# A change to a kernel

A Trainium2 kernel in raw Bass. Each change is traced through the code before it is run; then its result is given, and at the end why.

## The inputs

From the reference program:

~~~python
D_MODEL = 1024
BATCH = 1
SEQ = 512
DEPTH = 2
N_MIXERS = 4
DN_ALPHA = (2.0 * DEPTH) ** 0.25
DN_BETA = (8.0 * DEPTH) ** -0.25
LN_EPS = 1e-5
GDN_HEADS = 8
GDN_DK = D_MODEL // GDN_HEADS
GDN_DV = D_MODEL // GDN_HEADS
GDN_CONV = 4
GDN_CHUNK = 64
RET_HEADS = 4
RET_DK = D_MODEL // RET_HEADS
RET_DV = 2 * D_MODEL // RET_HEADS
RET_CHUNK = 128
RET_ROPE_BASE = 10000.0
GMLP_CHUNK = 128
GMLP_WIDTH = 2 * D_MODEL
GMLP_GROUPS = 8
SB_HEADS = 16
SB_DH = D_MODEL // SB_HEADS
SB_BLOCK = 128
FFN_HIDDEN = ((8 * D_MODEL // 3 + 255) // 256) * 256
FFN_CONV = 3
F32 = jnp.float32
DEPTH_2 = 1
HG_HEADS = 4
HG_HD = 128
HG_WIDTH = HG_HEADS * HG_HD
HG_CHUNK = 64
NSA_HEADS = 8
NSA_KV_HEADS = 2
NSA_HD = 64
NSA_GROUP = NSA_HEADS // NSA_KV_HEADS
NSA_WIDTH = NSA_HEADS * NSA_HD
NSA_KV_WIDTH = NSA_KV_HEADS * NSA_HD
N_BRANCH = 3
CMP_BLOCK = 32
CMP_STRIDE = 16
CMP_HIDDEN = 256
SLC_BLOCK = 64
SLC_TOPK = 16
SLC_Q_CHUNK = 64
WIN = 512
WIN_Q_BLOCK = 128
ROPE_DIM = NSA_HD // 4
def setup_inputs(seed=0):
    out = dict(first_inputs(seed))
    for name, value in second_inputs(seed + 1).items():
        if name != "x":
            out[name + "_2"] = value
    return out
def setup_inputs(seed=0):
    import zlib
    import numpy as np
    out = dict(_drawn_inputs(seed))
    spreads = {}
    factors = {'cond_b': 8.0,
     'ada_b': 4.429,
     'ffn_conv_b': 8.0,
     'gdn_norm_w': 8.0,
     'norm1_g_2': 6.833,
     'hg_norm_g_2': 22.073,
     'q_norm_g_2': 93.804,
     'k_norm_g_2': 30.593,
     'pe_cmp_2': 200.0,
     'norm2_g_2': 20.198,
     'conv_b_2': 20.775}
    for name, (base, spread) in spreads.items():
        noise = np.random.default_rng([zlib.crc32(name.encode()), seed]).standard_normal(out[name].shape)
        drawn = base * np.exp(spread * noise) if base else spread * noise
        out[name] = __import__('jax').numpy.asarray(drawn.astype(out[name].dtype))
    for name, factor in factors.items():
        out[name] = (out[name] * factor).astype(out[name].dtype)
    return out
~~~

## The kernel

This version passes the check below. Parts that the changes do not touch are left out, as marked.

~~~python
from contextlib import ExitStack
import numpy as np
import concourse.bass as bass
from concourse import mybir
ACT = mybir.ActivationFunctionType
ALU = mybir.AluOpType
F32 = mybir.dt.float32
I32 = mybir.dt.int32
AX = mybir.AxisListType.X
P = 128
D = 1024
T = 512
KC = D // P
# ... lines 14 to 19 left out
FC = FF // P
GH = 8
# ... lines 22 to 24 left out
CB, CS = 32, 16
NCMP = (T - CB) // CS + 1
NEG = -1e30
MAGIC = 1.5 * 2.0 ** 23
SLOTS = 3
SLOT = 4096
# ... lines 31 to 33 left out
        self.n, self.plan, self.engine = 0, plan, engine
    def tick(self, *name):
        self.n += 1
        if name:
            self.plan[(self.engine, *name)] = self.n
        return 1
    def mark(self, *name):
        self.plan[(self.engine, *name)] = self.n
# ... lines 42 to 72 left out
def program(nc, dr, out, plan):
    loads = load_order()
    load_at = {key: n for n, key in enumerate(loads)}
    with ExitStack() as ctx:
        def sb(name, shape, dt=F32):
            return ctx.enter_context(nc.sbuf_tensor(name, shape, dt))
        def sem(name):
            return ctx.enter_context(nc.semaphore(name))
        B = [ctx.enter_context(nc.psum_tensor(f"bank{i}", [P, 512], F32)) for i in range(8)]
        B4 = [b[:, :].rearrange("p (i c) -> p i c", c=P) for b in B]
        pe_done, act_done, dve_done, pool_done = (sem(n) for n in ("pe_done", "act_done", "dve_done", "pool_done"))
        ring_full = [sem(f"ring_full{s}") for s in range(SLOTS)]
# ... lines 85 to 90 stand in the diff
        nsa_tables_in = sem("nsa_tables_in")
        stored = sem("stored")
        PE, AC, DV, PO = (Steps(plan, e) for e in ("pe", "act", "dve", "pool"))
        DONE = {"pe": pe_done, "act": act_done, "dve": dve_done, "pool": pool_done}
        def at(*name):
            return plan.get(name, 1)
        ring = sb("ring", [P, SLOTS, SLOT])
        XT = sb("XT", [P, KC, T])
        HT = sb("HT", [P, KC, T])
        arena = sb("arena", [P, 26000])
        ident = sb("ident", [P, P])
        maskL = sb("maskL", [P, 7, P])
        maskU = sb("maskU", [P, 7, P])
        causal = sb("causal", [P, 4, P])
        ones = sb("ones", [P, 4, P])
        sel = sb("sel", [P, GH, P])
        mod = sb("mod", [P, 3, 48])
        mod1 = sb("mod1", [P, 3, 48])
        ada_b = sb("ada_b", [P, 3, 48])
        lnp = sb("lnp", [P, 6, KC, 2])
        ffc = sb("ffc", [P, 3, FC, 2, 4])
        gconv = sb("gconv", [P, 3 * GH, 4])
        gvec = sb("gvec", [P, 16])
        cvec = sb("cvec", [P, 3, KC])
        evec = sb("evec", [P, 2, KC])
        wab = sb("wab", [P, KC, 64])
        small = sb("small", [P, 64])
        rqk = sb("rqk", [P, 16])
        comb_v = sb("comb_v", [P, 4, KC])
        def region(offset, *shape):
            size = int(np.prod(shape))
            v = arena[:, offset:offset + size]
            if len(shape) == 2:
                v = v.rearrange("p (a b) -> p a b", b=shape[1])
            if len(shape) == 3:
                v = v.rearrange("p (a b c) -> p a b c", b=shape[1], c=shape[2])
            return v
# ... lines 128 to 131 left out
        def begin(eng, me, stage):
            n = stages.index(stage) if stage in stages else (stages.append(stage) or len(stages) - 1)
            if n and eng is not None:
                for other, steps in (("pe", PE), ("act", AC), ("dve", DV), ("pool", PO)):
                    v = plan.get((other, "end", stages[n - 1]), 0)
                    if v:
                        eng.wait_ge(DONE[other], v)
        def slot_of(pe, key):
            n = load_at[key]
            pe.wait_ge(ring_full[n % SLOTS], 16 * (n // SLOTS + 1))
            return ring[:, n % SLOTS, :]
        def units(pe, key, kc=KC, width=P):
            v = slot_of(pe, key)
            n = min(SLOT // (kc * width), 4)
            return v[:, 0:n * kc * width].rearrange("p (u k n) -> p u k n", u=n, k=kc)
        def used(key):
            PE.mark("used", load_at[key])
        ada_acc = [region(20480 + n * T, 4, P) for n in range(2)]
# ... lines 150 to 157 left out
        def pe_ada_sums(pe, i, b):
            for g in range(4):
                pe.wait_ge(dve_done, at("dve", "ada", i, 4 * b + g))
                acc = acc_of(i, 4 * b + g).rearrange("p u c -> p (u c)")
                last = nc.tensor.matmul(ada_bank(b)[32 * g:32 * g + 32, :], ones[:, 0, 0:32], acc, start=True, stop=True)
            last.then_inc(pe_done, PE.tick("ada_sums", i, b))
        def act_ada_rows(act, i, b):
            act.wait_ge(pe_done, at("pe", "ada_sums", i, b))
            nc.scalar.activation(ada_rows(b), ada_bank(b)[:, :], ACT.Copy).then_inc(act_done, AC.tick("ada_rows", i, b))
# ... lines 167 to 171 left out
        def dve_ada_columns(dve, i, b):
            dve.wait_ge(pe_done, at("pe", "ada_columns", i, b))
            for g in range(4):
                c = 16 * b + 4 * g
                nc.vector.tensor_tensor(mod[:, i, c:c + 4], B4[7][:, :, 32 * g], ada_b[:, i, c:c + 4], ALU.add).then_inc(dve_done, DV.tick())
            dve.wait_ge(dve_done, DV.n)
            c = 16 * b
            nc.vector.tensor_scalar(mod1[:, i, c:c + 16], mod[:, i, c:c + 16], 1.0, None, ALU.add).then_inc(dve_done, DV.tick("mod", i, c + 16))
        def pe_ada(pe, i, l):
            pe.wait_ge(dve_done, at("dve", "ada", i, l))
            for u in range(4):
                c = 64 + 48 * i + 4 * l + u
# ... lines 184 to 217 stand in the diff
            if k0 == 0:
                dve.wait_ge(ring_full[n % SLOTS], 16 * (n // SLOTS + 1))
                if i and l >= LATE:
                    dve.wait_ge(pe_done, at("pe", "ada_columns", i, (l - LATE) // 4))
                elif i == 1 and l < 2:
                    dve.wait_ge(pe_done, at("pe", "ada", 0, 10 + l))
# ... lines 224 to 230 stand in the diff
                if k == 0:
                    ins = nc.vector.tensor_scalar(acc, w[:, :, 0, :], evec[:, e, 0:1], None, ALU.mult)
                else:
                    dve.wait_ge(dve_done, ada_step[0])
                    ins = nc.vector.scalar_tensor_tensor(out=acc, in0=w[:, :, k, :], scalar=evec[:, e, k:k + 1], in1=acc,
                                                         op0=ALU.mult, op1=ALU.add)
                ins.then_inc(dve_done, DV.tick("ada", i, l))
# ... lines 238 to 244 left out
        def pe_residual(pe, tag, key_of, kc, src, per_load, has_mean, has_squares=True):
            begin(pe, "pe", tag)
            for n in range(KC):
                w = units(pe, key_of(n // per_load), kc)
                bank = B[n % 2]
# ... lines 250 to 257 left out
        def pe_sums(pe, tag, last_chunk, has_mean, has_squares):
# ... lines 259 to 267 left out
            if has_squares:
                pe.wait_ge(act_done, at("act", tag, "square", KC - 1))
                nc.tensor.matmul(B[3][:, :], ones[:, 1, :], squares[(KC - 1) % 2], start=False, stop=True)\
                    .then_inc(pe_done, PE.tick(tag, "sums", KC - 1))
# ... lines 272 to 440 left out
        def down_weights(dve, i, p):
# ... lines 442 to 444 left out
            def first():
# ... lines 446 to 579 left out
        def dve_layer_norm(dve, tag, stats, which, i, sc, sh, scaled):
# ... lines 581 to 591 left out
            def wide(v, part):
# ... lines 593 to 665 left out
        def pool_layer_norm(pool, tag, after="modulated"):
# ... lines 667 to 722 left out
        def dve_weights(dve, i, j):
# ... lines 724 to 729 left out
            def first():
# ... lines 731 to 756 left out
        def dve_up(dve, i):
# ... lines 758 to 791 left out
            def ada(j, half):
# ... lines 793 to 800 left out
            for j in range(FC + 1):
                if j < FC:
                    Bg, Bx = up_bank(j), B[2 + j % 2]
                    first, second = dve_weights(dve, i, min(j + 1, FC - 1))
# ... lines 805 to 844 left out
        def act_up(act, i):
# ... lines 846 to 863 left out
            for j in range(FC + 1):
# ... lines 865 to 872 left out
                if j:
                    act.wait_ge(dve_done, at("dve", tag, "conv", j - 1))
                    nc.scalar.activation(ffn_y[:, (j - 1) % 2, :], ffn_y[:, (j - 1) % 2, :], ACT.Silu).then_inc(act_done, AC.tick(tag, "gate", j - 1))
            AC.mark("end", tag)
        def dve_mod(dve, i, c0, c1, l):
            dve.wait_ge(pe_done, at("pe", "ada", i, l))
            nc.vector.tensor_tensor(mod[:, i, c0:c1], B[7][:, 64 + 48 * i + c0:64 + 48 * i + c1], ada_b[:, i, c0:c1], ALU.add)\
                .then_inc(dve_done, DV.tick())
            dve.wait_ge(dve_done, DV.n)
            nc.vector.tensor_scalar(mod1[:, i, c0:c1], mod[:, i, c0:c1], 1.0, None, ALU.add).then_inc(dve_done, DV.tick("mod", i, c1))
# ... lines 883 to 900 left out
        def pe_dense4(pe, key, n0, n1):
            h = key[1]
            w = units(pe, key)
            for n in range(n0, n1):
                u, k = n // KC, n % KC
                if k == 0:
                    if u >= 2:
                        pe.wait_ge(dve_done, at("dve", "gdn", "conv", h, u - 2))
                    elif h and u == 0:
                        pe.wait_ge(dve_done, at("dve", "gdn", "conv", h - 1, 2))
                    elif h and u == 1:
                        pe.wait_ge(act_done, at("act", "gdn", "z", h - 1))
                last = nc.tensor.matmul(B[u % 2][:, :], w[:, u, k, :], HT[:, k, :], start=(k == 0), stop=(k == KC - 1))
                if k == KC - 1:
                    last.then_inc(pe_done, PE.tick("gdn", "proj", h, u))
# ... lines 916 to 924 stand in the diff
            pe.wait_ge(act_done, at("act", "gdn", "rows"))
            pe.wait_ge(dve_done, at("dve", "gdn", "rows"))
            for i in range(NT):
                last = nc.tensor.transpose(B4[3][:, i, :], ROWS[:, i * P:(i + 1) * P], ident[:, :])
            last.then_inc(pe_done, PE.tick("gdn", "cols"))
# ... lines 930 to 947 stand in the diff
            def kk(h):
                pe.wait_ge(dve_done, at("dve", "gdn", "khat", h))
                for i in range(NT):
                    last = nc.tensor.matmul(B4[6][:, i, :], G["ks4"][:, i, :], G["ks4"][:, i, :], start=True, stop=True)
                last.then_inc(pe_done, PE.tick("gdn", "kk", h))
            def lower(h):
                pe.wait_ge(dve_done, at("dve", "gdn", "L", h))
                for i in range(NT):
                    last = nc.tensor.transpose(B4[4][:, i, :], G["L4"][:, i, :], ident[:, :])
# ... lines 957 to 971 left out
            def vtok(h):
# ... lines 973 to 977 left out
                for i in range(NT):
                    last = nc.tensor.transpose(B4[3][:, i, :], G["vs4"][:, i, :], ident[:, :])
                last.then_inc(pe_done, PE.tick("gdn", "vtok", h))
            def osum(h):
# ... lines 982 to 988 stand in the diff
            lower(0)
            qk(0)
            ktok(0)
            for h in range(GH):
                more = h + 1 < GH
                def fill(n0, n1):
                    if more:
                        pe_dense4(pe, ("gdn", h + 1), 8 + n0, 8 + n1)
# ... lines 997 to 999 left out
                for l in range(1, 7):
# ... lines 1001 to 1021 left out
                    for i in range(NT):
                        last = nc.tensor.matmul(B4[4][:, i, :], G["Tm4"][:, i, :], G["E4"][:, i, :], start=True, stop=True)
# ... lines 1024 to 1027 left out
                    if l < 6 and more:
                        pe.wait_ge(dve_done, at("dve", "gdn", "inv", h, l))
                        for i in range(NT):
                            last = nc.tensor.transpose(B4[6][:, i, :], G["E4"][:, i, :], ident[:, :])
# ... lines 1032 to 1038 stand in the diff
                    pe.wait_ge(act_done, at("act", "gdn", "ln", h + 1))
                for i in range(NT):
                    last = nc.tensor.matmul(B4[2][:, i, :], G["E4"][:, i, :], G["vb4"][:, i, :], start=True, stop=True)
                last.then_inc(pe_done, PE.tick("gdn", "U", h))
                for i in range(NT):
                    last = nc.tensor.matmul(B4[3][:, i, :], G["kb4"][:, i, :], G["E4"][:, i, :], start=True, stop=True)
# ... lines 1045 to 1076 left out
        def act_gdn(act):
# ... lines 1078 to 1094 left out
            def raw(h):
                act.wait_ge(pe_done, at("pe", "gdn", "gcb", h))
                if h:
                    act.wait_ge(pool_done, at("pool", "gdn", "qe", h - 1))
                    act.wait_ge(dve_done, at("dve", "gdn", "QK", h - 1))
                else:
                    act.wait_ge(dve_done, at("dve", "gdn", "columns"))
                nc.scalar.activation(G["eg"], B[3][:, :], ACT.Copy)
                for i in range(NT):
                    nc.scalar.activation(G["dp4"][:, i, :], B4[3][:, i, :], ACT.Relu, bias=COLS[:, i, 8 + h:9 + h])
                    last = nc.scalar.activation(G["dn4"][:, i, :], B4[3][:, i, :], ACT.Relu, scale=-1.0, bias=COLS[:, i, h:h + 1])
                last.then_inc(act_done, AC.tick("gdn", "raw", h))
            def decays(h):
                act.wait_ge(act_done, at("act", "gdn", "raw", h))
                nc.scalar.activation(G["dp"], G["dp"], ACT.Exp, scale=-1.0).then_inc(act_done, AC.tick("gdn", "dp", h))
                nc.scalar.activation(G["dn"], G["dn"], ACT.Exp, scale=-1.0).then_inc(act_done, AC.tick("gdn", "dn", h))
                nc.scalar.activation(G["eg"], G["eg"], ACT.Exp).then_inc(act_done, AC.tick("gdn", "eg", h))
            def silu(h, u):
# ... lines 1113 to 1117 left out
                nc.scalar.activation(G[("qs", "ks", "vs")[u]], G[("cq", "ck", "cv")[u]], ACT.Silu).then_inc(act_done, AC.tick("gdn", "silu", h, u))
            def square(h, u):
                act.wait_ge(act_done, at("act", "gdn", "silu", h, u))
                if h:
                    act.wait_ge(pe_done, at("pe", "gdn", "sums", h - 1, u))
                nc.scalar.activation(G[("s1", "s2")[u]], G[("qs", "ks")[u]], ACT.Square).then_inc(act_done, AC.tick("gdn", "sq", h, u))
            def roots(h):
# ... lines 1125 to 1127 left out
                act.wait_ge(pe_done, at("pe", "gdn", "sums", h, 1))
                nc.scalar.activation(G["r2"], B[2][:, :], ACT.Ln, bias=gvec[:, 5:6]).then_inc(act_done, AC.tick())
                act.wait_ge(act_done, AC.n)
                nc.scalar.activation(G["r2"], G["r2"], ACT.Exp, scale=-0.5).then_inc(act_done, AC.tick("gdn", "rk", h))
                act.wait_ge(pe_done, at("pe", "gdn", "sums", h, 0))
                nc.scalar.activation(G["r1"], B[3][:, :], ACT.Ln, scale=float(P), bias=rqk[:, 0:1]).then_inc(act_done, AC.tick("gdn", "ln", h))
                act.wait_ge(act_done, AC.n)
                nc.scalar.activation(G["r1"], G["r1"], ACT.Exp, scale=-0.5).then_inc(act_done, AC.tick("gdn", "rq", h))
            def gate(h):
# ... lines 1137 to 1139 left out
                nc.scalar.activation(G["zs"], B[1][:, :], ACT.Silu).then_inc(act_done, AC.tick("gdn", "z", h))
            def lower(h):
                act.wait_ge(pe_done, at("pe", "gdn", "LT", h))
                nc.scalar.activation(G["LT"], B[4][:, :], ACT.Copy).then_inc(act_done, AC.tick("gdn", "LT", h))
            def oroot(h):
# ... lines 1145 to 1148 left out
                nc.scalar.activation(G["ro"], B[3][:, :], ACT.Ln, bias=gvec[:, 5:6]).then_inc(act_done, AC.tick("gdn", "oln", h))
                act.wait_ge(act_done, AC.n)
                nc.scalar.activation(G["ro"], G["ro"], ACT.Exp, scale=-0.5).then_inc(act_done, AC.tick("gdn", "ro", h))
# ... lines 1152 to 1161 stand in the diff
            decays(0)
            lower(0)
            for h in range(GH):
# ... lines 1165 to 1182 left out
                nc.scalar.activation(G["U"], B[2][:, :], ACT.Copy).then_inc(act_done, AC.tick("gdn", "U", h))
                act.wait_ge(pe_done, at("pe", "gdn", "W", h))
                nc.scalar.activation(G["W"], B[3][:, :], ACT.Copy).then_inc(act_done, AC.tick("gdn", "W", h))
# ... lines 1186 to 1190 left out
                nc.scalar.activation(OT_g[:, h, :], B[3][:, :], ACT.Copy, scale=gvec[:, 0:1]).then_inc(act_done, AC.tick("gdn", "oc", h))
# ... lines 1192 to 1195 left out
        def dve_conv4(dve, h, u, j0=0, j1=4):
# ... lines 1197 to 1201 left out
            for j in range(j0, j1):
                tap = gconv[:, u * GH + h, 3 - j:4 - j]
# ... lines 1204 to 1208 left out
                                                         op0=ALU.mult, op1=ALU.add)
                ins.then_inc(dve_done, DV.tick("gdn", "conv", h, u))
# ... lines 1211 to 1232 stand in the diff
            nc.vector.tensor_scalar(small[0:GH, 41:42], small[0:GH, 40:41], -1.0, None, ALU.mult).then_inc(dve_done, DV.tick())
            nc.vector.tensor_tensor(G["s1"][0:GH, :], G["s1"][0:GH, :], G["s2"][0:GH, :], ALU.add).then_inc(dve_done, DV.tick())
            dve.wait_ge(dve_done, DV.n)
            nc.vector.tensor_scalar(G["s1"][0:GH, :], G["s1"][0:GH, :], small[0:GH, 41:42], None, ALU.mult).then_inc(dve_done, DV.tick())
# ... lines 1237 to 1247 left out
            nc.vector.tensor_copy(COLS[:, :, :], B4[3]).then_inc(dve_done, DV.tick())
            dve.wait_ge(pe_done, at("pe", "gdn", "eglb"))
            nc.vector.tensor_copy(small[:, 8:40], B[4][:, 0:32]).then_inc(dve_done, DV.tick("gdn", "eglb"))
            dve.wait_ge(dve_done, DV.n)
            nc.vector.tensor_tensor(COLS[:, :, 40:48], COLS[:, :, 32:40], COLS[:, :, 64:72], ALU.mult).then_inc(dve_done, DV.tick())
            nc.vector.tensor_scalar(COLS[:, :, 8:16], COLS[:, :, 0:8], -1.0, None, ALU.mult).then_inc(dve_done, DV.tick("gdn", "columns"))
# ... lines 1254 to 1270 left out
            def d_first(h, part):
                if part == 0:
                    dve.wait_ge(dve_done, at("dve", "gdn", "L", h))
                    nc.vector.tensor_tensor(G["D4"], G["L4"], level(maskL, 0), ALU.mult).then_inc(dve_done, DV.tick("gdn", "LD0", h))
# ... lines 1275 to 1277 left out
            def e_first(h):
                dve.wait_ge(act_done, at("act", "gdn", "LT", h))
                nc.vector.tensor_tensor(G["E4"], G["LT4"], level(maskU, 0), ALU.mult).then_inc(dve_done, DV.tick())
# ... lines 1281 to 1291 left out
                dve.wait_ge(dve_done, at("dve", "gdn", "gated", h))
                nc.vector.tensor_tensor(OT_g[:, h, :], OT_g[:, h, :], G["ro"], ALU.mult).then_inc(dve_done, DV.tick("gdn", "out", h))
# ... lines 1294 to 1299 stand in the diff
            inner(0)
            for h in range(GH):
                bg, el = COLS[:, :, 40 + h:41 + h], COLS[:, :, 96 + h:97 + h]
                more = h + 1 < GH
                def tokens(i):
                    if i == 0:
                        dve.wait_ge(pe_done, at("pe", "gdn", "ktok", h))
                    nc.vector.tensor_scalar(G["kb4"][:, i, :], B4[2][:, i, :], bg[:, i, :], None, ALU.mult)
                    nc.vector.tensor_scalar(G["kd4"][:, i, :], B4[2][:, i, :], el[:, i, :], None, ALU.mult)\
                        .then_inc(dve_done, DV.tick("gdn", "tokens", h, i))
                for l in range(1, 7):
                    dve.wait_ge(pe_done, at("pe", "gdn", "LD", h, l))
                    nc.vector.tensor_tensor(G["Tm4"], B4[5], level(maskL, l), ALU.mult).then_inc(dve_done, DV.tick("gdn", "Tm", h, l))
# ... lines 1313 to 1357 left out
                            nc.vector.tensor_copy(gdn_S[:, 0, :], B[5][:, 0:P]).then_inc(dve_done, DV.tick("gdn", "S", h, 0))
# ... lines 1359 to 1409 left out
        def ret_places(kind, h, a):
            Z = ret_banks(kind, h)
# ... lines 1412 to 1414 left out
            row, next_row = B[Z + 2 * a], B[Z + 2 * a + 1]
# ... lines 1416 to 1434 left out
        def pe_out(pe, p, name, fresh=True):
            A11, A12, A21, A22 = out_quarters(p)
            Bg, Bx = out_banks[p]
            if name == "M1":
# ... lines 1439 to 1443 left out
                out_, w, x, first = Bg[:, 0:TH], A11, OT_r[:, 0:8, 0:TH], True
            elif name == "M5":
# ... lines 1446 to 1450 left out
                out_, w, x, first = Bg[:, TH:T], out_S1[p % 2], out_T1, True
            elif name == "M2":
                pe.wait_ge(act_done, at("act", "ret_out", "m1", p))
                out_, w, x, first = Bg[:, 0:TH], A12, OT_r[:, 8:16, 0:TH], False
            elif name == "M7":
# ... lines 1456 to 1459 left out
                out_, w, x, first = Bx[:, 0:TH], A21, out_T3, True
            elif name == "M4":
                pe.wait_ge(dve_done, at("dve", "ret_out", "T4", 1))
                pe.wait_ge(act_done, at("act", "ret_out", "m7", p))
                out_, w, x, first = Bx[:, 0:TH], A22, out_T4, False
            elif name == "M6":
                pe.wait_ge(dve_done, at("dve", "ret_out", "T2", 1))
                pe.wait_ge(dve_done, at("dve", "ret_out", "S2", p))
                out_, w, x, first = Bx[:, TH:T], A11, out_T2, True
            else:
                pe.wait_ge(dve_done, at("dve", "ret_out", "S4", p))
                pe.wait_ge(dve_done, at("dve", "ret_out", "t", p))
                out_, w, x, first = Bg[:, TH:T], A12, OT_r[:, 8:16, TH:T], False
# ... lines 1473 to 1631 left out
        def pe_ret(pe):
# ... lines 1633 to 1713 left out
            for h in range(RH):
                X = 4 - 4 * (h % 2)
# ... lines 1716 to 1742 left out
        def dve_ret(dve):
# ... lines 1744 to 1784 left out
            def rope(h):
                X = 4 - 4 * (h % 2)
# ... lines 1787 to 1797 left out
            def centred(h):
                X = 4 - 4 * (h % 2)
# ... lines 1800 to 1832 left out
            for h in range(RH):
                X = 4 - 4 * (h % 2)
# ... lines 1835 to 1901 left out
        def act_keep_ret(act, name, kind, h, a, before):
# ... lines 1903 to 1905 left out
            src, dst = (ret_places(kind, h, a)[0], ret_m1[a]) if name == "M1" else (ret_places(kind, h, a)[1], ret_m7[a])
# ... lines 1907 to 1909 left out
        def act_ret(act):
# ... lines 1911 to 1927 left out
            for h in range(RH):
                X, Y = 4 - 4 * (h % 2), 4 * (h % 2)
# ... lines 1930 to 1965 left out
        NX = region(o, 8, T); o += 8 * T
        HI = region(o, NT, T); o += NT * T
# ... lines 1968 to 1976 left out
        AHEAD = 3 * KC
        HG_SLOTS = 18
        FILL_TO = [96, 132, 168, KC * len(UNITS)]
        def fill_to(h, s):
            first = FILL_TO[h - 1] if h else AHEAD
# ... lines 1982 to 1984 left out
        def pe_fill(pe, steps, n):
            for step in range(steps[0], n):
                c, k = step // KC, step % KC
                kind, x = UNITS[c]
                bank = B[6 + c % 2]
# ... lines 1990 to 2009 left out
        def act_units(act, units_out, n):
            for c in range(units_out[0], n):
                kind, x = UNITS[c]
                bank = B[6 + c % 2]
# ... lines 2014 to 2021 left out
                else:
                    dst = HI[:, x, :] if kind == "i" else NX[:, x + 4 * (kind == "c"), :]
# ... lines 2024 to 2290 left out
        XP = region(0, 2, CB, 2 * NCMP)
# ... lines 2292 to 2305 left out
        SCALE = ND ** -0.5
# ... lines 2307 to 2444 left out
        def dve_nsa(dve):
# ... lines 2446 to 2449 left out
            def blocks_of(kv):
                for g in range(NG):
                    for a in range(2):
                        tok = NX[half(g), 4 + kv, a * CS:a * CS + NCMP * CS].rearrange("p (n l) -> p l n", l=CS)
                        dst = XP[half(g), kv, a * CS:(a + 1) * CS, g * NCMP:(g + 1) * NCMP]
# ... lines 2455 to 2476 left out
            def front(n):
# ... lines 2478 to 2491 left out
                else:
                    for g in range(NG):
                        S, c = B[SB[n % 2][g]], 2 * (n % 2) + g
                        nc.vector.tensor_tensor_reduce(out=S[:, 0:(i + 1) * P], in0=S[:, 0:(i + 1) * P], in1=tri[:, (3 - i) * P:4 * P],
                                                       scale=-SCALE, scalar=3e38, op0=ALU.add, op1=ALU.min,
# ... lines 2497 to 2533 left out
        def dve_o(dve, r):
# ... lines 2535 to 2537 left out
            nc.vector.tensor_copy(HT[half(1), 4 + r, :], B[5][half(1), :]).then_inc(dve_done, DV.tick("nsa", "o", r))
# ... lines 2539 to 2544 left out
        lbl = sb("lbl", [P, 2, HH])
        def load(name, dst, landed):
# ... lines 2547 to 2572 stand in the diff
            pe_residual(pe, "gdn_out", lambda l: ("gdn_out", l), KC, lambda k: OT_g[:, k, :], 4, True)
            begin(None, None, "norm0"); PE.mark("end", "norm0")
            pe_up(pe, 0)
            pe_down(pe, 0, True)
            begin(None, None, "norm1"); PE.mark("end", "norm1")
            pe_ret(pe)
            pe_ret_out(pe)
            begin(None, None, "norm2"); PE.mark("end", "norm2")
# ... lines 2581 to 2592 left out
        def _(sp):
            issued = list(range(len(loads)))
            for i in range(2):
                n = load_at[("ada", i + 1, 1)]
                issued[n:n + 2] = [load_at[("up", i, 2)], n]
# ... lines 2598 to 2607 stand in the diff
                    if loads[n - SLOTS][0] == "down":
                        sp.wait_ge(dve_done, at("dve", "used", n - SLOTS))
                src = dr["w"][key[0]]
                for x in key[1:]:
                    src = src[x]
# ... lines 2613 to 2628 stand in the diff
            act_residual(act, "gdn_out")
            act_layer_norm(act, "norm0", "gdn_out", up_hooks(act, 0))
# ... lines 2631 to 2640 left out
            nc.scalar.activation(small[:, 4:8], lbl[:, 0, :], ACT.Exp).then_inc(act_done, AC.tick())
            nc.scalar.activation(small[:, 8:12], lbl[:, 1, :], ACT.Exp).then_inc(act_done, AC.tick("bounds"))
# ... lines 2643 to 2648 left out
            for n in ORDER:
                act.wait_ge(dve_done, at("dve", "down2", "res", n))
                act.dma_start(out[:, n, :], XT[:, n, :]).then_inc(stored, 16)
# ... lines 2652 to 2673 stand in the diff
            dve.wait_ge(dve_done, DV.n)
            nc.vector.tensor_tensor(lbl[:, 0, :], lbl[:, 0, :], small[:, 48:52], ALU.subtract).then_inc(dve_done, DV.tick())
            nc.vector.tensor_tensor(lbl[:, 1, :], lbl[:, 1, :], small[:, 48:52], ALU.subtract).then_inc(dve_done, DV.tick())
# ... lines 2677 to 2692 left out
            dve_up(dve, 2)
            dve_down(dve, 2, 40, 2, False, False)
# ... lines 2695 to 2701 stand in the diff
            pool_layer_norm(pool, "norm0")
            PO.mark("end", "up0")
# ... lines 2704 to 2714 left out
            for s in ("mix_out", "norm5", "up2", "down2"):
                PO.mark("end", s)
# ... lines 2717 to 2723 stand in the diff
    c, m = i[:, None], i[None, :]
    low = np.stack([(c // (2 * s) == m // (2 * s)) & (c % (2 * s) >= s) & (m % (2 * s) < s) for s in LEVELS], 1).astype(f)
    upp = np.stack([(c // (2 * s) == m // (2 * s)) & (m % (2 * s) >= s) & (c % (2 * s) < s) for s in LEVELS], 1).astype(f)
    t = {"ident": np.eye(P, dtype=f), "maskL": low, "maskU": upp}
    t["causal"] = np.stack([(c > m).astype(f), (c <= m).astype(f), np.where(m > c, f(NEG), f(0)), ((c // 8 == m // 8) & (c <= m)).astype(f)], 1)
    t["ones"] = np.stack([np.full((P, P), v, f) for v in (1.0, 1 / D, 1 / 512, 1 / P)], 1)
    t["sel"] = np.repeat(np.eye(GH, dtype=f)[:, :, None], P, 2)
# ... lines 2731 to 2739 left out
    last = np.arange(NCMP) * CS + CB - 1
# ... lines 2741 to 2759 left out
def rows(w):
# ... lines 2761 to 2764 left out
def layout(x):
    f = np.float32
    t = tables()
    A = {}
# ... lines 2769 to 2833 left out
def kernel(**inputs):
    import concourse.bacc as bacc
    from concourse.bass_utils import run_bass_kernel_spmd
    A, W = layout({k: np.asarray(v) for k, v in inputs.items()})
# ... lines 2838 to 2840 left out
    for _ in range(2):
        nc = bacc.Bacc("TRN2", target_bir_lowering=False, num_devices=1)
        ap = {k: nc.dram_tensor(k, v.shape, mybir.dt.from_np(v.dtype), kind="ExternalInput").ap() for k, v in arrays.items()}
        dr = {k: ap[f"in_{k}"] for k in A}
# ... lines 2845 to 2850 left out
~~~

## The check

Each version is built for the chip and then run in the instruction-level simulator with its race detector on. The run must end, and the outputs must be finite and agree with the reference within bounds. A version can fail by a data race, a semaphore race, a deadlock, NaN or inf, wrong values, a read of memory that it has not written, or a refusal by the build. The simulator fills memory that was never written with NaN and refuses most reads of bytes that still belong to an earlier tile.

## Change 1, to the kernel above

~~~diff
--- before.py
+++ after.py
@@ -85,6 +85,7 @@
         vectors_in = sem("vectors_in")
         x_in = sem("x_in")
         gdn_in = sem("gdn_in")
+        masks_in = sem("masks_in")
         late_in = sem("late_in")
         first_ada_in = [sem(f"first_ada_in{l}") for l in range(1, 4)]
         ret_tables_in = sem("ret_tables_in")
@@ -184,34 +185,103 @@
                 last = nc.tensor.matmul(B[7][:, c:c + 1], ada_acc[l % 2][:, u, :], ones[:, 0, 0:1], start=True, stop=True)
             last.then_inc(pe_done, PE.tick("ada", i, l))
         first_ada = [region(SLOT * n, SLOT) for n in range(3)]
-        first_acc = {0: ada_acc[0], 2: ada_acc[1], 3: region(3 * SLOT, 4, P)}
-        def pe_first_ada(pe):
-            pe.wait_ge(first_ada_in[0], 16)
-            w = first_ada[0].rearrange("p (u k n) -> p u k n", u=4, k=KC)
+        FIRST = (0, 2, 1, 3)
+        first_rows = [region(13312 + n * T, T) for n in range(6)]
+        c32, e32 = (region(16384 + n * KC * 32, KC, 32) for n in range(2))
+        before, bias1 = small[:, 56:64], small[:, 48:56]
+        def pe_first_rows(bank, w, vec32):
+            for r in range(2):
+                for g in range(4):
+                    k = 4 * r + g
+                    last = nc.tensor.matmul(B4[bank][32 * g:32 * g + 32, :, :], vec32[:, k, :], w[:, :, k, :], start=(r == 0), stop=(r == 1))
+            return last
+        def pe_first_columns(bank, row):
             for u in range(4):
-                c = 68 + u
-                for k in range(KC):
-                    last = nc.tensor.matmul(B[7][:, c:c + 1], w[:, u, k, :], evec[:, 0, k:k + 1], start=(k == 0), stop=(k == KC - 1))
-            last.then_inc(pe_done, PE.tick("ada", 0, 1))
-        def dve_first_ada(dve, l):
-            if l:
-                dve.wait_ge(first_ada_in[l - 1], 16)
-                w = first_ada[l - 1].rearrange("p (u k n) -> p u k n", u=4, k=KC)
-            else:
-                n = load_at[("ada", 0, 0)]
-                dve.wait_ge(ring_full[n % SLOTS], 16 * (n // SLOTS + 1))
-                w = ring[:, n % SLOTS, :].rearrange("p (u k n) -> p u k n", u=4, k=KC)
-            acc = first_acc[l]
-            for k in range(KC):
-                if k == 0:
-                    ins = nc.vector.tensor_scalar(acc, w[:, :, 0, :], evec[:, 0, 0:1], None, ALU.mult)
+                last = nc.tensor.transpose(B4[bank][:, u, :], row[:, u * P:(u + 1) * P], ident[:, :])
+            return last
+        def pe_first(pe):
+            pe.wait_ge(vectors_in, 16 * N_VECTORS)
+            pe.wait_ge(dve_done, at("dve", "c32"))
+            for n in range(2):
+                pe_first_rows(n, units(pe, ("cond", n)), c32).then_inc(pe_done, PE.tick("cond", "rows", n))
+                used(("cond", n))
+            for n in range(2):
+                pe.wait_ge(act_done, at("act", "cond", "rows", n))
+                pe_first_columns(2 + n, first_rows[n]).then_inc(pe_done, PE.tick("cond", "columns", n))
+            pe.wait_ge(act_done, at("act", "e32"))
+            def columns(m):
+                pe.wait_ge(act_done, at("act", "first", "rows", m))
+                pe_first_columns(m, first_rows[2 + m]).then_inc(pe_done, PE.tick("first", "columns", m))
+            for m, l in enumerate(FIRST):
+                if l:
+                    pe.wait_ge(first_ada_in[l - 1], 16)
+                    w = first_ada[l - 1].rearrange("p (u k n) -> p u k n", u=4, k=KC)
                 else:
+                    w = units(pe, ("ada", 0, 0))
+                pe_first_rows(4 + m, w, e32).then_inc(pe_done, PE.tick("first", "rows", m))
+                if l == 0:
+                    used(("ada", 0, 0))
+                if m:
+                    columns(m - 1)
+            columns(3)
+            PE.mark("end", "cond")
+        def act_first(act):
+            act.wait_ge(vectors_in, 16 * N_VECTORS)
+            nc.scalar.activation(evec[:, 1, :], cvec[:, 2, :], ACT.Silu).then_inc(act_done, AC.tick())
+            for n in range(2):
+                act.wait_ge(pe_done, at("pe", "cond", "rows", n))
+                nc.scalar.activation(first_rows[n], B[n][:, :], ACT.Copy).then_inc(act_done, AC.tick("cond", "rows", n))
+            act.wait_ge(dve_done, at("dve", "condition"))
+            wide = before.rearrange("p (k o) -> p k o", o=1).to_broadcast([P, KC, 32])
+            nc.scalar.activation(e32, wide, ACT.Silu).then_inc(act_done, AC.tick("e32"))
+            nc.scalar.activation(evec[:, 0, :], before, ACT.Silu).then_inc(act_done, AC.tick("conditions"))
+            for name, dst in (("wab", wab), ("gvec", gvec), ("sel", sel[0:GH]), ("gconv", gconv), ("ones", ones)):
+                load(name, dst, gdn_in)
+            for m in range(4):
+                act.wait_ge(pe_done, at("pe", "first", "rows", m))
+                nc.scalar.activation(first_rows[2 + m], B[4 + m][:, :], ACT.Copy).then_inc(act_done, AC.tick("first", "rows", m))
+            act.wait_ge(x_in, 16)
+            act.wait_ge(dve_done, at("dve", "first", "mod", 3))
+            for n in (6, 7):
+                nc.scalar.activation(HT[:, n, :], XT[:, n, :], ACT.Identity, scale=mod1[:, 0, 8 + n:9 + n], bias=mod[:, 0, n:n + 1])\
+                    .then_inc(act_done, AC.tick("gdn", "input", n))
+            for name, dst in (("causal", causal), ("maskL", maskL), ("maskU", maskU)):
+                load(name, dst, masks_in)
+            AC.mark("end", "cond")
+        def dve_first(dve):
+            dve.wait_ge(vectors_in, 16 * N_VECTORS)
+            nc.vector.tensor_copy(c32, cvec[:, 0, :].rearrange("p (k o) -> p k o", o=1).to_broadcast([P, KC, 32])).then_inc(dve_done, DV.tick("c32"))
+            nc.vector.tensor_scalar(bias1, ada_b[:, 0, 8:16], 1.0, None, ALU.add).then_inc(dve_done, DV.tick())
+            for n in range(2):
+                dve.wait_ge(pe_done, at("pe", "cond", "columns", n))
+                nc.vector.reduce_sum(before[:, 4 * n:4 * n + 4], B4[2 + n][:, :, 0::32], AX).then_inc(dve_done, DV.tick())
+            dve.wait_ge(dve_done, DV.n)
+            nc.vector.tensor_tensor(before, before, cvec[:, 1, :], ALU.add).then_inc(dve_done, DV.tick("condition"))
+            def modulated(n):
+                nc.vector.tensor_scalar(HT[:, n, :], XT[:, n, :], mod1[:, 0, 8 + n:9 + n], mod[:, 0, n:n + 1], ALU.mult, ALU.add)\
+                    .then_inc(dve_done, DV.tick("gdn", "input", n))
+            total = small[:, 42:46]
+            for m, l in enumerate(FIRST):
+                c = 4 * l
+                dve.wait_ge(pe_done, at("pe", "first", "columns", m))
+                if m:
+                    dve.wait_ge(dve_done, at("dve", "first", "mod", m - 1))
+                nc.vector.reduce_sum(total, B4[m][:, :, 0::32], AX).then_inc(dve_done, DV.tick())
+                dve.wait_ge(dve_done, DV.n)
+                if l >= 2:
+                    nc.vector.tensor_tensor(mod1[:, 0, c:c + 4], total, bias1[:, c - 8:c - 4], ALU.add).then_inc(dve_done, DV.tick())
+                else:
+                    nc.vector.tensor_tensor(mod[:, 0, c:c + 4], total, ada_b[:, 0, c:c + 4], ALU.add).then_inc(dve_done, DV.tick())
+                DV.mark("first", "mod", m)
+                if m == 1:
+                    dve.wait_ge(x_in, 16)
                     dve.wait_ge(dve_done, DV.n)
-                    ins = nc.vector.scalar_tensor_tensor(out=acc, in0=w[:, :, k, :], scalar=evec[:, 0, k:k + 1], in1=acc,
-                                                         op0=ALU.mult, op1=ALU.add)
-                ins.then_inc(dve_done, DV.tick("ada", 0, l))
-            if l == 0:
-                DV.mark("used", n)
+                    for n in range(4):
+                        modulated(n)
+            dve.wait_ge(dve_done, at("dve", "first", "mod", 3))
+            modulated(4)
+            modulated(5)
+            DV.mark("end", "cond")
         def dve_ada(dve, i, l, k0=0, k1=KC):
             n = load_at[("ada", i, l)]
             e = int(i == 2)
@@ -224,7 +294,8 @@
                 elif i == 2:
                     dve.wait_ge(pe_done, at("pe", "ada_columns", 1, 2))
                 elif i == 0:
-                    dve.wait_ge(pe_done, at("pe", "ada", 0, l - 2 if l > 5 else 3))
+                    if l > 5:
+                        dve.wait_ge(pe_done, at("pe", "ada", 0, l - 2))
             w = ring[:, n % SLOTS, :].rearrange("p (u k n) -> p u k n", u=4, k=KC)
             acc = acc_of(i, l)
             for k in range(k0, k1):
@@ -916,9 +987,12 @@
             if n1 == 4 * KC:
                 used(key)
         def pe_gdn(pe):
-            begin(pe, "pe", "gdn")
-            pe.wait_ge(dve_done, at("dve", "gdn", "input"))
+            begin(None, None, "gdn")
             for k in range(KC):
+                if k < 6:
+                    pe.wait_ge(dve_done, at("dve", "gdn", "input", k))
+                else:
+                    pe.wait_ge(act_done, at("act", "gdn", "input", k))
                 last = nc.tensor.matmul(B[3][0:64, :], wab[:, k, :], HT[:, k, :], start=(k == 0), stop=(k == KC - 1))
             last.then_inc(pe_done, PE.tick("gdn", "ab"))
             pe_dense4(pe, ("gdn", 0), 0, 16)
@@ -930,18 +1004,19 @@
             for h in range(GH):
                 last = nc.tensor.matmul(B[4][:, 4 * h:4 * h + 4], sel[0:GH, h, :], EGL[0:GH, :], start=True, stop=True)
             last.then_inc(pe_done, PE.tick("gdn", "eglb"))
-            pe_dense4(pe, ("gdn", 0), 16, 32)
+            pe_dense4(pe, ("gdn", 0), 16, 24)
             def gcb(h):
                 if h:
                     pe.wait_ge(act_done, at("act", "gdn", "vb", h - 1))
                 else:
                     pe.wait_ge(dve_done, at("dve", "gdn", "eglb"))
                 nc.tensor.matmul(B[3][:, :], sel[0:GH, h, :], ROWS[0:GH, :], start=True, stop=True).then_inc(pe_done, PE.tick("gdn", "gcb", h))
-            def sums(h):
+            def key_sum(h):
                 pe.wait_ge(act_done, at("act", "gdn", "sq", h, 1))
                 if h:
                     pe.wait_ge(dve_done, at("dve", "gdn", "tokens", h - 1, NT - 1))
                 nc.tensor.matmul(B[2][:, :], ones[:, 0, :], G["s2"], start=True, stop=True).then_inc(pe_done, PE.tick("gdn", "sums", h, 1))
+            def query_sum(h):
                 pe.wait_ge(act_done, at("act", "gdn", "sq", h, 0))
                 pe.wait_ge(act_done, at("act", "gdn", "raw", h))
                 nc.tensor.matmul(B[3][:, :], ones[:, 0, :], G["s1"], start=True, stop=True).then_inc(pe_done, PE.tick("gdn", "sums", h, 0))
@@ -982,7 +1057,10 @@
                 pe.wait_ge(act_done, at("act", "gdn", "oc", h))
                 nc.tensor.matmul(B[3][:, :], ones[:, 3, :], G["so"], start=True, stop=True).then_inc(pe_done, PE.tick("gdn", "oss", h))
             gcb(0)
-            sums(0)
+            pe_dense4(pe, ("gdn", 0), 24, 28)
+            key_sum(0)
+            pe_dense4(pe, ("gdn", 0), 28, 32)
+            query_sum(0)
             pe_dense4(pe, ("gdn", 1), 0, 4)
             kk(0)
             pe_dense4(pe, ("gdn", 1), 4, 8)
@@ -1032,7 +1110,8 @@
                         last.then_inc(pe_done, PE.tick("gdn", "DT", h, l))
                     fill(4 * l - 1, 4 * l)
                     if l == 5 and more:
-                        sums(h + 1)
+                        key_sum(h + 1)
+                        query_sum(h + 1)
                 pe.wait_ge(dve_done, at("dve", "gdn", "inv", h, 6))
                 pe.wait_ge(act_done, at("act", "gdn", "vb", h))
                 if more:
@@ -1152,10 +1231,10 @@
             for name, dst in (("lnp", lnp), ("ffc", ffc), ("comb", comb), ("headsum", headsum), ("rot", rot), ("w2c", w2c),
                               ("pecmp", pecmp), ("cmask", cmask), ("lbl", lbl)):
                 load(name, dst, late_in)
-            raw(0)
             for u in range(2):
                 silu(0, u)
                 square(0, u)
+            raw(0)
             silu(0, 2)
             gate(0)
             roots(0)
@@ -1211,22 +1290,13 @@
                 conv_step[0] = DV.n
         def dve_gdn(dve):
             begin(dve, "dve", "gdn")
-            dve.wait_ge(act_done, at("act", "conditions"))
-            dve_first_ada(dve, 0)
-            dve_first_ada(dve, 2)
-            dve_first_ada(dve, 3)
-            dve_mod(dve, 0, 0, 16, 3)
-            dve.wait_ge(x_in, 16)
-            dve.wait_ge(gdn_in, 16 * N_GDN_IN)
-            dve.wait_ge(dve_done, DV.n)
-            for n in range(KC):
-                last = nc.vector.tensor_scalar(HT[:, n, :], XT[:, n, :], mod1[:, 0, 8 + n:9 + n], mod[:, 0, n:n + 1], ALU.mult, ALU.add)
-            last.then_inc(dve_done, DV.tick("gdn", "input"))
+            dve.wait_ge(act_done, at("act", "gdn", "input", 7))
             for n in range(KC):
                 nc.vector.tensor_scalar(XT[:, n, :], XT[:, n, :], ALPHA, None, ALU.mult).then_inc(dve_done, DV.tick())
             nc.vector.memset(reset[0:GH, :], 1.0).then_inc(dve_done, DV.tick())
             nc.vector.memset(rqk[:, 0:1], float(P) * 1e-6).then_inc(dve_done, DV.tick())
             nc.vector.memset(ROWS, 0.0).then_inc(dve_done, DV.tick("gdn", "zeros"))
+            dve.wait_ge(gdn_in, 16 * N_GDN_IN)
             dve.wait_ge(dve_done, DV.n)
             nc.vector.memset(reset[0:GH, 0::P], 0.0).then_inc(dve_done, DV.tick())
             dve.wait_ge(act_done, at("act", "gdn", "softplus"))
@@ -1294,6 +1364,7 @@
             khat(0)
             qhat(0)
             lower(0)
+            dve.wait_ge(masks_in, 16 * N_MASKS)
             d_first(0, 0)
             d_first(0, 1)
             e_first(0)
@@ -2547,26 +2618,7 @@
             nc.scalar.dma_start(dst[tuple([slice(None)] * len(dst.shape))], dr[name]).then_inc(landed, 16)
         @block.tensor
         def _(pe):
-            pe.wait_ge(vectors_in, 16 * N_VECTORS)
-            w = units(pe, ("cond", 0))
-            for u in range(4):
-                for k in range(KC):
-                    last = nc.tensor.matmul(B[7][:, u:u + 1], w[:, u, k, :], cvec[:, 0, k:k + 1], start=(k == 0), stop=(k == KC - 1))
-            last.then_inc(pe_done, PE.tick("cond", 0))
-            used(("cond", 0))
-            pe.wait_ge(dve_done, at("dve", "cond", 1))
-            for u in range(4):
-                last = nc.tensor.matmul(B[7][:, 4 + u:5 + u], ada_acc[0][:, u, :], ones[:, 0, 0:1], start=True, stop=True)
-            last.then_inc(pe_done, PE.tick("cond", 1))
-            pe.wait_ge(act_done, at("act", "conditions"))
-            pe_first_ada(pe)
-            for l in (0, 2, 3):
-                pe.wait_ge(dve_done, at("dve", "ada", 0, l))
-                for u in range(4):
-                    c = 64 + 4 * l + u
-                    last = nc.tensor.matmul(B[7][:, c:c + 1], first_acc[l][:, u, :], ones[:, 0, 0:1], start=True, stop=True)
-                last.then_inc(pe_done, PE.tick("ada", 0, l))
-            PE.mark("end", "cond")
+            pe_first(pe)
             pe.wait_ge(gdn_in, 16 * N_GDN_IN)
             pe_gdn(pe)
             pe.wait_ge(late_in, 16 * N_LATE)
@@ -2598,10 +2650,11 @@
             for n in issued:
                 key = loads[n]
                 if n == SLOTS:
-                    for l in range(1, 4):
+                    for l in FIRST[1:]:
+                        if l == FIRST[3]:
+                            sp.dma_start(XT[:, :, :], dr["xT"]).then_inc(x_in, 16)
                         sp.dma_start(first_ada[l - 1], dr["w"]["ada"][0][l]).then_inc(first_ada_in[l - 1], 16)
-                    sp.dma_start(XT[:, :, :], dr["xT"]).then_inc(x_in, 16)
-                if n >= SLOTS and (loads[n - SLOTS][0] == "ada" or loads[n - SLOTS] == ("cond", 1)):
+                if n >= SLOTS and loads[n - SLOTS][0] == "ada" and loads[n - SLOTS] != ("ada", 0, 0):
                     sp.wait_ge(dve_done, at("dve", "used", n - SLOTS))
                 elif n >= SLOTS:
                     sp.wait_ge(pe_done, at("pe", "used", n - SLOTS))
@@ -2613,16 +2666,9 @@
                 sp.dma_start(ring[:, n % SLOTS, 0:src.shape[-1]], src).then_inc(ring_full[n % SLOTS], 16)
         @block.scalar
         def _(act):
-            for name, dst in (("cvec", cvec), ("ada_b", ada_b), ("ones", ones)):
+            for name, dst in (("cvec", cvec), ("ident", ident), ("ada_b", ada_b)):
                 load(name, dst, vectors_in)
-            act.wait_ge(vectors_in, 16 * N_VECTORS)
-            act.wait_ge(dve_done, at("dve", "condition"))
-            nc.scalar.activation(evec[:, 0, :], evec[:, 0, :], ACT.Silu).then_inc(act_done, AC.tick())
-            nc.scalar.activation(evec[:, 1, :], cvec[:, 2, :], ACT.Silu).then_inc(act_done, AC.tick("conditions"))
-            AC.mark("end", "cond")
-            for name, dst in (("wab", wab), ("gvec", gvec), ("sel", sel[0:GH]), ("gconv", gconv), ("ident", ident), ("causal", causal),
-                              ("maskL", maskL), ("maskU", maskU)):
-                load(name, dst, gdn_in)
+            act_first(act)
             act.wait_ge(gdn_in, 16 * N_GDN_IN)
             act_gdn(act)
             act.wait_ge(late_in, 16 * N_LATE)
@@ -2652,22 +2698,7 @@
             act.wait_ge(stored, 16 * KC)
         @block.vector
         def _(dve):
-            dve.wait_ge(vectors_in, 16 * N_VECTORS)
-            n = load_at[("cond", 1)]
-            dve.wait_ge(ring_full[n % SLOTS], 16 * (n // SLOTS + 1))
-            w = ring[:, n % SLOTS, :].rearrange("p (u k n) -> p u k n", u=4, k=KC)
-            for k in range(KC):
-                if k == 0:
-                    ins = nc.vector.tensor_scalar(ada_acc[0], w[:, :, 0, :], cvec[:, 0, 0:1], None, ALU.mult)
-                else:
-                    dve.wait_ge(dve_done, DV.n)
-                    ins = nc.vector.scalar_tensor_tensor(out=ada_acc[0], in0=w[:, :, k, :], scalar=cvec[:, 0, k:k + 1], in1=ada_acc[0],
-                                                         op0=ALU.mult, op1=ALU.add)
-                ins.then_inc(dve_done, DV.tick("cond", 1))
-            DV.mark("used", n)
-            dve.wait_ge(pe_done, at("pe", "cond", 1))
-            nc.vector.tensor_tensor(evec[:, 0, :], B[7][:, 0:KC], cvec[:, 1, :], ALU.add).then_inc(dve_done, DV.tick("condition"))
-            DV.mark("end", "cond")
+            dve_first(dve)
             dve_gdn(dve)
             dve.wait_ge(late_in, 16 * N_LATE)
             nc.vector.tensor_tensor(small[:, 48:52], lbl[:, 0, :], lbl[:, 1, :], ALU.max).then_inc(dve_done, DV.tick())
@@ -2695,7 +2726,7 @@
         @block.gpsimd
         def _(pool):
             PO.mark("end", "cond")
-            pool.wait_ge(gdn_in, 16 * N_GDN_IN)
+            pool.wait_ge(masks_in, 16 * N_MASKS)
             pool_gdn(pool)
             pool.wait_ge(late_in, 16 * N_LATE)
             PO.mark("end", "gdn_out")
@@ -2717,7 +2748,7 @@
 _a = 6.28125
 _b = float(np.float32(np.round((2 * np.pi - _a) * 2 ** 21) / 2 ** 21))
 TWO_PI = (_a, _b, float(np.float32(2 * np.pi - _a - _b)))
-N_VECTORS, N_GDN_IN, N_LATE = 3, 8, 9
+N_VECTORS, N_GDN_IN, N_MASKS, N_LATE = 3, 5, 3, 9
 def tables():
     f = np.float32
     i = np.arange(P)
~~~

### Trace

1. Hunks in order.
 - `masks_in`: a new semaphore.
 - `pe_first_ada` and `dve_first_ada` go. `pe_first`, `act_first` and `dve_first` arrive, using arena 13312 to 16896, `small[:, 42:64]`, banks 0 to 7, and ticks "cond", "first" and "gdn","input",n.
 - `dve_ada`: the wait for `i == 0`, `l <= 5` goes.
 - `pe_gdn`: `begin(None, None, "gdn")`, with per-k input waits before the matmuls into `B[3][0:64, :]`. `sums` splits into `key_sum` and `query_sum`; the dense4 range is cut.
 - ACT: `raw(0)` moves after the two squares.
 - `dve_gdn`: the first modulation leaves. The `gdn_in` wait moves down and a `masks_in` wait joins after `lower(0)`.
 - PE, ACT and DVE block bodies call the new functions. The sync queue reorders its first loads. Pool waits on `masks_in`. Counts become `N_VECTORS, N_GDN_IN, N_MASKS, N_LATE = 3, 5, 3, 9`.

2. Counts. `vectors_in` receives cvec, ident and ada_b: 3, so 48. `gdn_in` receives wab, gvec, sel, gconv and ones: 5, so 80. `masks_in` receives causal, maskL and maskU: 3, so 48. All three agree with the constants.

3. Is each constant loaded before its first read? `pe_first` reads `c32`, `e32`, `ident`, ring slots and `first_ada`. `ident` is covered by the `vectors_in` wait, `c32` by `at("dve", "c32")`, `e32` by `at("act", "e32")`. `ones` and `wab` are first used after `pe.wait_ge(gdn_in, 16 * N_GDN_IN)`. On DVE, `lower(0)` precedes the mask wait and its body is left out; Pool's body is left out too. No guess is made about either.

4. Regions. `first_ada` is 0 to 12288, `first_rows` 13312 to 16384, `c32` and `e32` 16384 to 16896, `ada_acc` from 20480. They are disjoint. `small`: `total` 42:46, `bias1` 48:56, `before` 56:64, while columns 40 and 41 are used later. Disjoint as well.

5. Operands. `pe_first_rows` uses a stationary of 32 columns, a moving operand of 4x128 = 512, and an output at partitions 32g of one bank: 512 fp32 is one full 2 KiB bank. The groups g lie in different quadrants, which the Trainium skill's PSUM page gives as separate zero regions, so the second quadrant's `start` does not clear the first's bits. For one g, r=0 starts and r=1 adds. Each of the four quadrants sums two k, and `reduce_sum` over `0::32` adds columns 0, 32, 64, 96 of the transposed block: eight k in all. The arithmetic holds.

6. Could the sync queue hang? It issues three ring loads, then for `FIRST[1:]` = 2, 1, 3: ada 2, ada 1, XT, ada 3. After that it waits for PE's `used` marks of the cond slots and of ada (0,0), each made after its tick. PE needs only those loads, ACT's row copies and DVE's "c32"; ACT needs "condition", which needs the cond columns. No cycle is visible here.

7. Bank reuse inside `pe_first`. Cond rows fill banks 0 and 1, and ACT copies them. Cond columns fill banks 2 and 3, and DVE reduces them before "condition". The first-row matmuls go to banks 4 to 7. `columns(m)` goes to bank m: banks 0 and 1 follow the waits on `at("act", "cond", "rows", n)`; banks 2 and 3 follow "e32", which follows "condition". Each reuse here has its wait.

8. Who reads banks 0 to 3 last, and what orders PE's next writes to them? DVE reads bank m by `nc.vector.reduce_sum(total, B4[m][:, :, 0::32], AX)`. For m=3 that is bank 3, all 128 partitions. PE's next write, after `columns(3)`, is in `pe_gdn`: `nc.tensor.matmul(B[3][0:64, :], wab[:, k, :], HT[:, k, :], start=(k == 0), ...)`, the same bank, partitions 0 to 63. The removed `pe.wait_ge(dve_done, at("dve", "gdn", "input"))` used to wait for DVE's first modulation; `begin(None, None, "gdn")` waits for nothing.

9. Does the per-k wait replace it? At k=0 PE waits `at("dve", "gdn", "input", 0)`. That tick is made by `modulated(0)`, called under `if m == 1:` in the loop. Counting DVE's ticks: c32 is 1, bias1 is 2, two reductions 3 and 4, condition 5. Then m=0 gives 6 and 7, m=1 gives 8 and 9, inputs 0 to 3 give 10 to 13, m=2 gives 14 and 15, and m=3 gives 16 (the read of bank 3) and 17. So k=0 waits for 10, and k=1 to 3 for 11, 12 and 13, all below 16. Only k=4 (`modulated(4)`, tick 18) passes the read.

10. Can another wait on PE order it? `columns(3)` waits on ACT's "first","rows",3, which does not depend on DVE's m=3 reduction: ACT's loop over m waits only on PE. Next comes `pe.wait_ge(gdn_in, 80)`, DMAs that ACT issued before that loop. No DVE value above 13 is required. ACT's wait on `at("dve", "first", "mod", 3)` reaches PE only at k=6.

11. The machine view. The l=3 weights are loaded last, behind XT, so DVE may well have finished inputs 0 to 3 and m=2 by then. PE transposes into bank 3, increments, finds its waits met, and starts k=0 on bank 3 while DVE has only just been released to read it. The Trainium skill states that a TensorE write and a VectorE access to one bank and quadrant at once is a collision, unarbitrated by the hardware. The bytes also overlap: k=0 with `start=True` overwrites partitions 0 to 63, columns 0, 32 and so on, that hold the modulation sums. This is an unordered write against a read on every schedule.

12. The remaining places. `pe_dense4` writes banks 0 and 1 after the k=6 and k=7 waits on ACT, hence after "mod",3. ACT's `activation` for n 6 and 7 reads `mod` and `mod1` after that mark. `XT` is scaled by ALPHA after `at("act", "gdn", "input", 7)`. For the moved `raw(0)`: `key_sum(0)` needs only sq 1, and `query_sum(0)` needs raw, whose `gcb(0)` was issued earlier. No cycle.

13. Weighing. The counts, regions and start-up order hold. The bank 3 hazard of steps 8 to 11 is unordered whatever the timing, and it is met before any output exists. A lost race would also bend `mod1[:, 0, 12:16]`, but a race detector should report the pair first. The forecast is a data race on bank 3 between the "ab" matmul and the last `reduce_sum`.

Verdict before the run: it fails with a data race (chance of passing: 4 in 100).

### Result

The version failed with a data race.

~~~text
PsumBankConflict: PSUM bank conflict (core 0): PE WRITE(bank3) and the earlier DVE READ(bank3) both use PSUM bank 3, partitions 0-31, and nothing orders them: the earlier instruction is DVE instruction #16 and engine PE is only synchronized with DVE instructions through #10.
Prior Instruction I-12040 : DVE TensorReduce wait:S[dve_done]>=15 out=[dt.float32@small_set+42:[[64, 128], [1, 4]]] in=[dt.float32@bank3_set:[[512, 128], [128, 4], [32, 4]]] op=AluOpType.add axis=AxisListType.X  update:S[dve_done]++1
Current Instruction I-141 :  PE Matmult wait:S[dve_done]>=10 out=[dt.float32@bank3_set:[[512, 64], [1, 512]]] in=[dt.float32@HT_set:[[4096, 128], [1, 512]], dt.float32@wab_set:[[512, 128], [1, 64]]] start_tensor_calc=True stop_tensor_calc=False tile_size=(128, 64) tile_position=(0, 0) 
~~~

## Trying a fix

Steps 8 to 10 found this fault. DVE instruction #16 is the m=3 `reduce_sum` of bank 3; PE's `B[3][0:64, :]` matmul waits only for count 10, the tick of `modulated(0)`. The repair here orders PE behind count 16; `at("dve", "first", "mod", 3)`, 17, does so.

~~~diff
--- before.py
+++ after.py
@@ -989,4 +989,5 @@
         def pe_gdn(pe):
             begin(None, None, "gdn")
+            pe.wait_ge(dve_done, at("dve", "first", "mod", 3))
             for k in range(KC):
                 if k < 6:
~~~

Count 17 comes after the reduction that is count 16, so every matmul of the ab group follows DVE's last read of bank 3. DVE reaches 17 from `columns(3)`, which PE issues before this wait, and from XT, which the sync queue loads without waiting for it, so no cycle arises. The remaining risk is a fault hidden until now, such as a mask read before `masks_in` in the left-out bodies of DVE or ACT. Chance of passing: 88 in 100.

The patched version passed the check.

The run confirms that a wait for count 17 orders the ab group behind the read; it was not run on a chip. This cures the fault. It gives up overlap: for `k` 0 to 3 the input waits, 10 to 13, now add nothing. Another place to mend is to put the transposes of `m = 3` in bank 4, which ACT has copied by then, and to reduce them from there. The forecast's mask risk was a guess at left-out bodies; the pass shows no such fault.

## Why change 1 failed

The rule is the one on the Trainium skill's PSUM page: accesses of two engines to one bank and quadrant need an order between them, whatever the bytes. Before the change, one wait on the "input" tick, made after all of DVE's first modulation, stood ahead of the bank 3 matmuls.

A chip is open to harm: a TensorE write during a VectorE read there raises an error and can corrupt the read, and `start=True` also overwrites the sums being read. No chip run is shown.

The trace in hindsight. The forecast was right, and steps 8 to 10 decided it; their tick list and the claim that nothing else orders the pair hold. Step 6's "PE needs only those loads, ACT's row copies and DVE's "c32"" leaves out PE's wait on `at("act", "e32")`; that wait rests on "condition", which step 6 does follow, so no cycle is missed. Step 3 left the body of `lower(0)` and Pool's body open because they are not printed; the passing run of the patched version is consistent with no fault there. No second fault showed.

To carry over. When a stage-wide wait is replaced by waits on single results, recount the tick each one stands for and compare it with the tick of another engine's last access to each PSUM bank and quadrant that the next stage touches, and to any SBUF bytes it reuses. An access with a later tick needs some other wait to order it. Here the result ticked earlier than a read of the bank being reused, and no other wait stood between them.
